# A change to a kernel

A Trainium2 kernel in raw Bass. Each change is traced through the code before it is run; then its result is given, and at the end why.

## The inputs

From the reference program:

~~~python
D_MODEL = 1024
BATCH = 1
SEQ = 256
DEPTH = 1
MEM_LEN = 256
EPS = 1e-5
GLA_HEADS = 4
GLA_WIDTH_V = D_MODEL // 2
GLA_DV = GLA_WIDTH_V // GLA_HEADS
GLA_DK = GLA_DV // 2
GLA_WIDTH_K = GLA_HEADS * GLA_DK
GLA_GATE_RANK = 16
GLA_TAU = 16.0
GLA_CHUNK = 64
SGU_WIDTH = D_MODEL // 2
SGU_GROUPS = 4
SGU_GROUP_DIM = SGU_WIDTH // SGU_GROUPS
SGU_CHUNK = 128
N_BRANCH = 2
OFF_Q = 0
OFF_K = OFF_Q + GLA_WIDTH_K
OFF_V = OFF_K + GLA_WIDTH_K
OFF_R = OFF_V + GLA_WIDTH_V
OFF_A = OFF_R + GLA_WIDTH_V
OFF_U = OFF_A + GLA_GATE_RANK
OFF_SV = OFF_U + SGU_WIDTH
OFF_G = OFF_SV + SGU_WIDTH
IN_COLS = OFF_G + N_BRANCH * D_MODEL
XATTN_HEADS = 4
XATTN_DH = D_MODEL // XATTN_HEADS
N_EXPERTS = 32
TOP_K = 4
D_FF_EXPERT = D_MODEL
SWIGLU_ALPHA = 1.702
SWIGLU_LIMIT = 7.0
MOE_BLOCK = 128
kernel_name = 'hybrid_gla_sgu_xattn_moe_layer'
_drawn_inputs = setup_inputs
def setup_inputs(seed: int = 0) -> dict:
    key = jax.random.key(seed)
    keys = iter(jax.random.split(key, 40))
    f32 = jnp.float32
    def nrm(shape, scale):
        return jax.random.normal(next(keys), shape, f32) * scale
    L = DEPTH
    return {
        'x': nrm((BATCH, SEQ, D_MODEL), 1.0),
        'mem': nrm((BATCH, MEM_LEN, D_MODEL), 1.0),
        'norm_mix_g': 1.0 + nrm((L, D_MODEL), 0.02),
        'w_in': nrm((L, D_MODEL, IN_COLS), D_MODEL ** -0.5),
        'gla_w_a2': nrm((L, GLA_GATE_RANK, GLA_WIDTH_K), GLA_GATE_RANK ** -0.5),
        'gla_b_a': nrm((L, GLA_WIDTH_K), 0.1),
        'gla_out_g': 1.0 + nrm((L, GLA_WIDTH_V), 0.02),
        'sgu_norm_g': 1.0 + nrm((L, SGU_WIDTH), 0.02),
        'sgu_norm_b': nrm((L, SGU_WIDTH), 0.02),
        'sgu_w': nrm((L, SGU_GROUPS, SGU_CHUNK, SGU_CHUNK), SGU_CHUNK ** -0.5),
        'sgu_b': 1.0 + nrm((L, SGU_GROUPS, SGU_CHUNK), 0.1),
        'w_proj_a': nrm((L, GLA_WIDTH_V, D_MODEL), GLA_WIDTH_V ** -0.5),
        'w_proj_b': nrm((L, SGU_WIDTH, D_MODEL), SGU_WIDTH ** -0.5),
        'w_mix_out': nrm((L, D_MODEL, D_MODEL), D_MODEL ** -0.5),
        'norm_x_g': 1.0 + nrm((L, D_MODEL), 0.02),
        'norm_mem_g': 1.0 + nrm((L, D_MODEL), 0.02),
        'w_xq': nrm((L, D_MODEL, D_MODEL), D_MODEL ** -0.5),
        'w_xk': nrm((L, D_MODEL, D_MODEL), D_MODEL ** -0.5),
        'w_xv': nrm((L, D_MODEL, D_MODEL), D_MODEL ** -0.5),
        'w_xo': nrm((L, D_MODEL, D_MODEL), D_MODEL ** -0.5),
        'norm_ffn_g': 1.0 + nrm((L, D_MODEL), 0.02),
        'w_router': nrm((L, D_MODEL, N_EXPERTS), D_MODEL ** -0.5),
        'b_router': nrm((L, N_EXPERTS), 0.01),
        'w_e1': nrm((L, N_EXPERTS, D_MODEL, 2 * D_FF_EXPERT), D_MODEL ** -0.5),
        'b_e1': nrm((L, N_EXPERTS, 2 * D_FF_EXPERT), 0.01),
        'w_e2': nrm((L, N_EXPERTS, D_FF_EXPERT, D_MODEL), D_FF_EXPERT ** -0.5),
        'b_e2': nrm((L, N_EXPERTS, D_MODEL), 0.01),
        'norm_final_g': 1.0 + nrm((D_MODEL,), 0.02),
    }
def setup_inputs(seed=0):
    import zlib
    import numpy as np
    out = dict(_drawn_inputs(seed))
    spreads = {}
    factors = {'sgu_norm_g': 2.738,
     'sgu_norm_b': 3.291,
     'norm_x_g': 5.209,
     'norm_mem_g': 3.605,
     'b_e1': 32.356,
     'b_e2': 37.381,
     'norm_final_g': 9.697,
     'norm_ffn_g': 4.334,
     'b_router': 8.0}
    for name, (base, spread) in spreads.items():
        noise = np.random.default_rng([zlib.crc32(name.encode()), seed]).standard_normal(out[name].shape)
        drawn = base * np.exp(spread * noise) if base else spread * noise
        out[name] = jnp.asarray(drawn.astype(out[name].dtype))
    for name, factor in factors.items():
        out[name] = (out[name] * factor).astype(out[name].dtype)
    return out
~~~

## The kernel

This version passes the check below. Parts that the changes do not touch are left out, as marked.

~~~python
from contextlib import ExitStack
import concourse.bass as bass
from concourse import mybir
P = 128
F32 = mybir.dt.float32
F32R = mybir.dt.float32r
I32 = mybir.dt.int32
U32 = mybir.dt.uint32
ALU = mybir.AluOpType
ACT = mybir.ActivationFunctionType
AX = mybir.AxisListType.X
EPS = 1e-5
T = 256
TT = T // P
D = 1024
DC = D // P
HALF = 512
# ... lines 18 to 20 left out
SGU_G = 4
XH, XDH = 4, 256
N_EXP, TOPK, LIMIT, ALPHA = 32, 4, 7.0, 1.702
SLOTS = 64
ROUNDS = T // SLOTS
VEXP = ROUNDS * N_EXP
# ... lines 27 to 31 left out
HALF_CHUNK = 2 * D
CHUNK = 2 * HALF_CHUNK
# ... lines 34 to 37 left out
FIRST_EXPERTS, UNROLL, LAST_EXPERTS = 4, 2, 2
ENDS = FIRST_EXPERTS + LAST_EXPERTS
# ... lines 40 to 43 left out
LAST_HALVED = [(LAST_EXPERTS - 1) * CHUNKS + c for c in range(W1_CHUNKS - 1, CHUNKS)]
# ... lines 45 to 48 left out
COLUMNS = VEXP + 2
assert ENDS + MAX_LOOPS * UNROLL + 2 <= COLUMNS
assert UNROLL * CHUNKS % N_CHUNK_SLOTS == 0
LOADS_PER_SLOT = UNROLL * CHUNKS // N_CHUNK_SLOTS
PIECES = ["qk", "v", "r", "sv", "u", "ga0", "ga1", "gb0", "gb1", "pa", "pb", "xk0", "xk1",
          "mx0", "mx1", "xv0", "xv1", "xq0", "xq1", "xo0", "xo1"]
LAST_USE = {"qk": "k", "v": "v1", "r": "r1", "sv": "sv1", "u": "u1", "ga0": "ga10", "ga1": "ga11",
            "gb0": "gb10", "gb1": "gb11", "pa": "ya11", "pb": "yb11", "xk0": "kT1", "xk1": "kT3",
# ... lines 57 to 63 stand in the diff
    return [prefix + g for g in TN]
GROUPS = (["vecs"] + each("xT") + ["aL", "q", "k", "la", "v0", "v1", "r0", "r1", "sv0", "sv1", "wsT", "u0", "u1",
                                   "att0", "att1", "koT"] + each("memT")
# ... lines 67 to 72 left out
          + ["x200", "x210", "x201", "hf00", "hf10", "x211", "hf01", "lg0", "lg1", "pos0", "pos1", "hf11", "gT"])
HIGH_BY_SCALAR = ["xT10", "xT01", "xT11", "memT01", "memT11", "oT0", "oT1", "sboT0", "sboT1", "mT00", "mT01", "mT10", "mT11", "hT01", "hT11",
                  "ao0", "ao1", "ao2", "ao3"]
HIGH_BY_VECTOR = ["xT00", "memT00", "memT10", "hT00", "hT10"]
INDEX = {g: n for n, g in enumerate(GROUPS)}
N_BANKS = 8
# ... lines 79 to 87 stand in the diff
assert [bank_of(g) for g in SUM_BANK_BEFORE] == SUM_BANKS
assert all(INDEX[g] + N_BANKS > INDEX["gT"] for g in SUM_BANK_BEFORE)
def use_of(group):
    return INDEX[group] // N_BANKS + 1
def layer_program(nc, a, out):
    with ExitStack() as ctx:
        def sb(name, shape, dt=F32):
            return ctx.enter_context(nc.sbuf_tensor(name, shape, dt))
        def sem(name):
            return ctx.enter_context(nc.semaphore(name))
        ps = ctx.enter_context(nc.psum_tensor("ps", [P, N_BANKS, HALF], F32))
        raw = sb("raw", [P, N_RAW_SLOTS * PIECE_HALF])
        with ExitStack() as early:
            def early_sb(name, shape):
                return early.enter_context(nc.sbuf_tensor(name, shape, F32R))
# ... lines 103 to 106 left out
        with ExitStack() as early:
            def early_sb(name, shape, dt=F32):
                return early.enter_context(nc.sbuf_tensor(name, shape, dt))
# ... lines 110 to 122 left out
        free_slot = sb("free_slot", [P, CHUNK])
        with ExitStack() as early:
            def early_sb(name, shape, dt=F32):
                return early.enter_context(nc.sbuf_tensor(name, shape, dt))
# ... lines 127 to 130 left out
            scan_keep = early_sb("scan_keep", [P, T])
            keep_att = early_sb("keep_att", [P, P])
            vec_rows = early_sb("vec_rows", [38, P])
        b1_parts = ctx.enter_context(nc.sbuf_tensor("b1_parts", [P, D], F32R))
        pick_e = ctx.enter_context(nc.sbuf_tensor("pick_e", [P, P], F32R))
        pick = sb("pick", [P, COLUMNS])
        same_half = sb("same_half", [P, P])
        normed = sb("normed", [P, TT, D])
# ... lines 139 to 145 stand in the diff
        stat = sb("stat", [P, 192])
        G_MIX, G_X, G_MEM, B_A, B_SGU, G_FFN = 0, 8, 16, 24, 26, 30
        N_X, N_MEM, N_X1, N_X2, N_OUT, EPS_COL = 128, 136, 144, 152, 160, 191
# ... lines 149 to 155 stand in the diff
        def cut(v, *dims):
            if len(dims) == 2:
                return v.rearrange("p (a b) -> p a b", a=dims[0])
            return v.rearrange("p (a b c) -> p a b c", a=dims[0], b=dims[1])
        z = cut(carve(512), 2, T)
        lns = cut(carve(512), 2, T)
        cum = cut(carve(512), 2, T)
        ec = cut(carve(512), 2, T)
# ... lines 164 to 171 left out
        at[0] = LAST_SLOT
# ... lines 173 to 179 left out
        w_sgu = cut(sgu_vectors[:, 2 * WV:3 * WV], SGU_G, P)
        w_sguT = cut(sgu_vectors[:, 3 * WV:4 * WV], SGU_G, P)
        o_rows = cut(shared[:, 0:1024], TT, WV)
        oT, sboT = hT[:, :, 0:4, :], hT[:, :, 4:8, :]
        sq_o = cut(shared[:, 1024:2048], TT, WV)
        at[0] = 0
        kT = cut(carve(2048), DC, T)
# ... lines 187 to 216 stand in the diff
        raw_full = [sem(f"raw_full{b}") for b in range(N_RAW_SLOTS)]
        chunk_full = [sem(f"chunk_full{b}") for b in range(N_CHUNK_SLOTS)]
        names = """high_made low_made first_half_used wa_split high_by_scalar high_by_vector x_in0 x_in1 mem_in
            small_in wa_in wa2_in wsgu_in gsgu_in wr_in gffn_in gfin_in b1_in b2_in out_sent ident_made
            consts_made diag_made x1_ss x2_ss f_ss wsgu_masked x_sq x_std x_rstd mem_sq
            mem_std mem_rstd mem_normed z_abs z_exp z_ln logs_made cum_made cum_exp cum_neg_exp cum_diff
# ... lines 223 to 232 stand in the diff
        def raw_half(n):
            k = n % N_RAW_SLOTS
            return raw[:, k * PIECE_HALF:(k + 1) * PIECE_HALF]
# ... lines 236 to 239 left out
        def split_used(eng, m):
            if m % 2 == 0:
                eng.wait_ge(s["first_half_used"], m // 2 + 1)
            else:
                filled(eng, LAST_USE[PIECES[m // 2]])
        def late_slot(n):
            return late[:, n * CHUNK:(n + 1) * CHUNK]
        def raw_slot(n):
            return raw[:, n * CHUNK:(n + 1) * CHUNK]
# ... lines 249 to 255 stand in the diff
        def slot_of(c, step_is_first):
            return (c if step_is_first else FIRST_CHUNKS + c) % N_CHUNK_SLOTS
        def w1_part(c, i, step_is_first):
            return chunk_slots[slot_of(c, step_is_first)][:, i * HALF_CHUNK:(i + 1) * HALF_CHUNK]
        def w2_part(c, i, step_is_first):
            return chunk_slots[slot_of(c, step_is_first)][:, i * D:(i + 1) * D]
        g_final = chunk_slots[2][:, 0:D]
        def bank(group):
            return ps[:, bank_of(group), :]
        def filled(eng, group):
            eng.wait_ge(bank_filled[bank_of(group)], use_of(group))
        def emptied(eng, group):
            eng.wait_ge(bank_emptied[bank_of(group)], use_of(group))
        w_in = a["w_in"]
        def piece_source(name):
            def cols(w, lo):
# ... lines 272 to 281 left out
        def _(sp):
# ... lines 283 to 297 left out
            def load_chunk(c, e, step_is_first=False):
                slot = slot_of(c, step_is_first)
                sp.dma_start(chunk_slots[slot], chunk_source(c, e)).then_inc(chunk_full[slot], 16)
            def load_half_chunk(c, e, half, step_is_first=False):
                slot, cols = slot_of(c, step_is_first), slice(half * HALF_CHUNK, (half + 1) * HALF_CHUNK)
                done = chunk_full[slot] if step_is_first or half == 0 else s[f"last_half{LAST_HALVED.index(c)}"]
                sp.dma_start(chunk_slots[slot][:, cols], chunk_source(c, e)[:, cols]).then_inc(done, 16)
# ... lines 305 to 327 left out
            for n in range(N_RAW_SLOTS, HALVES):
# ... lines 329 to 337 left out
                if n == 2 * PIECES.index("xk0"):
                    filled(sp, "o1")
                    for q in range(4):
                        cols = a["b_e1"][0].rearrange("e (h j n) -> e h j n", h=2, j=2)[:, :, q // 2, :]
# ... lines 342 to 381 left out
            sp.wait_ge(s["trips_made"], 1)
# ... lines 383 to 400 left out
            sp.dma_start(g_final, a["norm_final_g"].rearrange("(a d) -> a d", a=1).to_broadcast([P, D])).then_inc(
                s["gfin_in"], 16)
            out_rows = out[0].rearrange("(t p) d -> p t d", p=P)
            for t in range(TT):
                sp.wait_ge(s["f_made"], t + 1)
                sp.dma_start(out_rows[:, t, 0:HALF], normed[:, t, 0:HALF]).then_inc(s["out_sent"], 16)
            sp.wait_ge(s["out_sent"], 64)
        @block.gpsimd
        def _(pool):
            g = nc.gpsimd
            g.memset(ident[:], 0.0).then_inc(s["ident_made"], 1)
            pool.wait_ge(s["ident_made"], 1)
            g.affine_select(out=ident[:], in_=ident[:], compare_op=ALU.not_equal, fill=1.0, base=0,
                            pattern=[[-1, P]], channel_multiplier=1).then_inc(s["ident_made"], 1)
            g.memset(eps, EPS).then_inc(s["ident_made"], 1)
            def low_part(m):
                pool.wait_ge(s["high_made"], m + 1)
                high, low = (pair(m)[:, i].rearrange("p c n -> p (c n)") for i in range(2))
                g.tensor_tensor(low, raw_half(m), high, ALU.subtract).then_inc(s["low_made"], 1)
# ... lines 420 to 427 left out
            g.affine_select(out=upper[:], in_=ones[:], compare_op=ALU.is_ge, fill=0.0, base=-1,
                            pattern=[[1, P]], channel_multiplier=-1)
            g.affine_select(out=keep_att[:], in_=ones[:], compare_op=ALU.is_ge, fill=0.0, base=0,
# ... lines 431 to 436 stand in the diff
            g.memset(keep_att[0:64, 64:128], 0.0).then_inc(s["consts_made"], 1)
            g.tensor_copy(ones_r[:], ones[:])
            g.tensor_copy(upper_r[:], upper[:]).then_inc(s["consts_made"], 1)
            low_part(0)
            low_part(1)
            for m in range(2, HALVES):
                if m == 2 * PIECES.index("u"):
                    pool.wait_ge(s["wsgu_in"], 16)
                    g.affine_select(out=w_sgu, in_=w_sgu, compare_op=ALU.is_ge, fill=0.0, base=0,
                                    pattern=[[0, SGU_G], [-1, P]], channel_multiplier=1).then_inc(s["wsgu_masked"], 1)
                low_part(m)
                if m == 2 * PIECES.index("xk0") + 1:
                    for tn in TN:
# ... lines 450 to 453 left out
                        g.tensor_tensor(normed[:, t, c], normed[:, t, c], side[:, t, c], ALU.add).then_inc(s["mixed"], 1)
        @block.scalar
        def _(sc):
# ... lines 457 to 463 left out
            def squares(src, scratch, col, done):
                for t in range(TT):
                    A.activation(scratch[:, t, :], src[:, t, :], ACT.Square,
                                 accum_out=stat[:, col + t:col + t + 1]).then_inc(s[done], 1)
            def root(dst, src, width, ready, need, done):
                sc.wait_ge(s[ready], need)
                A.activation(dst, src, ACT.Sqrt, scale=1.0 / width, bias=eps).then_inc(s[done], 1)
            def half_squares(name, col, t, n, scratch):
                c = slice(n * HALF, (n + 1) * HALF)
                A.activation(scratch[:, t, c], rows[:, t, c], ACT.Square,
                             accum_out=stat[:, col + 2 * t + n:col + 2 * t + n + 1]).then_inc(s[name + "_sq"], 1)
            def copy_out(group, dst):
                filled(sc, group)
                A.activation(dst, bank(group)[0:dst.shape[0], :].rearrange("p (a b) -> p a b", a=dst.shape[1])
                             if len(dst.shape) == 3 else bank(group), ACT.Copy).then_inc(
# ... lines 479 to 622 left out
            def soft(h):
                sc.wait_ge(s["s_max"], h + 1)
                for t in range(TT):
                    A.activation(probs[:, h, t, :], bank(f"sc{h}")[:, t * T:(t + 1) * T], ACT.Exp,
                                 bias=stat[:, 32 + 2 * h + t:33 + 2 * h + t],
                                 accum_out=stat[:, 48 + 2 * h + t:49 + 2 * h + t]).then_inc(s["s_exp"], 1)
            def normalise(h):
# ... lines 630 to 633 left out
                last.then_inc(bank_emptied[bank_of(f"sc{h}")], 1)
# ... lines 635 to 653 left out
            def x2_root(t):
                sc.wait_ge(s["x2_sq"], 3 + t)
                sc.wait_ge(s["x2_ss"], 2)
                A.activation(stat[:, N_X2 + 6 + t:N_X2 + 7 + t], stat[:, N_X2 + 2 * t + 1:N_X2 + 2 * t + 2], ACT.Sqrt,
                             scale=1.0 / D, bias=stat[:, N_X2 + 4 + t:N_X2 + 5 + t]).then_inc(s["x2_std"], 1)
# ... lines 659 to 672 left out
            for t in range(TT):
                sc.wait_ge(s["top_neg"], t + 1)
                A.activation(stat[:, 80 + 4 * t:84 + 4 * t], stat[:, 64 + 8 * t:68 + 8 * t], ACT.Exp,
                             bias=stat[:, 60 + t:61 + t], accum_out=stat[:, 88 + t:89 + t]).then_inc(s["gate_exp"], 1)
            def copy_gathered(need):
                sc.wait_ge(s["gather_filled"], need)
                by_part = gathered.rearrange("s (b i p) -> s b p i", b=W1_CHUNKS // 2, i=W1_SUB)
                in_rows = ps[:, GATHER_BANK, :].rearrange("s (b p i) -> s b p i", b=W1_CHUNKS // 2, i=W1_SUB)
                A.activation(by_part, in_rows, ACT.Copy).then_inc(s["gather_copied"], 1)
            A.preload_act_table(ACT.Sigmoid)
# ... lines 683 to 691 stand in the diff
                                 ps[:, ACT_BANKS[h], 0:2 * P].rearrange("p (a b) -> p a b", a=2), ACT.Copy).then_inc(
                        s["actT_made"], 1)
# ... lines 694 to 700 stand in the diff
            n = sc.value_load(trips[0:1, 0:1], min_val=MIN_LOOPS, max_val=MAX_LOOPS)
            with sc.Fori(0, n) as i:
                A.preload_act_table(ACT.Sigmoid)
                for k in range(UNROLL):
                    expert(i * UNROLL + (FIRST_EXPERTS + k))
            for k in range(LAST_EXPERTS):
# ... lines 707 to 713 stand in the diff
                sc.wait_ge(s["f_ss"], t + 1)
                sc.wait_ge(s["f_sq"], 2 * t + 2)
                A.activation(stat[:, N_OUT + 6 + t:N_OUT + 7 + t], stat[:, N_OUT + 2 * t:N_OUT + 2 * t + 1], ACT.Sqrt,
                             scale=1.0 / D, bias=stat[:, N_OUT + 4 + t:N_OUT + 5 + t]).then_inc(s["f_std"], 1)
# ... lines 718 to 721 left out
            for t in range(TT):
                sc.wait_ge(s["f_rstd"], t + 1)
# ... lines 724 to 727 left out
                sc.dma_start(out[0].rearrange("(t p) d -> p t d", p=P)[:, t, HALF:D], normed[:, t, HALF:D]).then_inc(
                    s["out_sent"], 16)
        @block.vector
        def _(ve):
            V = nc.vector
            def inv(col, n, std, done, need=1):
                ve.wait_ge(s[std], need)
                V.reciprocal(stat[:, col:col + n], stat[:, col:col + n]).then_inc(s[done], 1)
            def norm_tile(name, col, t, dst, done, squared, gain=None):
                ve.wait_ge(s[name + "_sq"], squared)
                ss = stat[:, col + 4 + t:col + 5 + t]
                V.tensor_tensor(ss, stat[:, col + 2 * t:col + 2 * t + 1], stat[:, col + 2 * t + 1:col + 2 * t + 2],
                                ALU.add).then_inc(s[name + "_ss"], 1)
                inv(col + 4 + t, 1, name + "_std", name + "_rstd", t + 1)
                ve.wait_ge(s[name + "_rstd"], t + 1)
                for n in range(2):
# ... lines 744 to 748 left out
                    ins.then_inc(s[done], 1)
            def copy_out(group, dst):
                filled(ve, group)
                V.tensor_copy(dst, bank(group).rearrange("p (a b) -> p a b", a=dst.shape[1])
                              if len(dst.shape) == 3 else bank(group)).then_inc(bank_emptied[bank_of(group)], 1)
            def plain_T(prefix, t, k, dst):
                copy_out(f"{prefix}{t}{k}", dst[:, 4 * k:4 * k + 4, t * P:(t + 1) * P])
            def low_of(group, dst, high):
                ve.wait_ge(s["high_by_scalar"], HIGH_BY_SCALAR.index(group) + 1)
                V.tensor_tensor(dst, bank(group).rearrange("p (a b) -> p a b", a=dst.shape[1]), high,
                                ALU.subtract).then_inc(bank_emptied[bank_of(group)], 1)
# ... lines 760 to 866 left out
            for n in range(3):
# ... lines 868 to 880 left out
                last.then_inc(bank_emptied[bank_of(f"kv{n}")], 1)
            for t in range(TT):
# ... lines 883 to 888 left out
                last.then_inc(bank_emptied[bank_of(f"mix{t}")], 1)
            for t in range(TT):
                ve.wait_ge(s["o_sq"], t + 1)
                V.tensor_reduce(stat[:, 16 + 4 * t:20 + 4 * t], sq_o[:, t, :].rearrange("p (h e) -> p h e", h=GLA_H),
                                AX, ALU.add).then_inc(s["o_ss"], 1)
            inv(16, 8, "o_std", "o_rstd")
            ve.wait_ge(s["o_rstd"], 1)
            for t in range(TT):
                V.tensor_tensor(o_rows[:, t, :].rearrange("p (h e) -> p h e", h=GLA_H),
                                bank(f"o{t}").rearrange("p (h e) -> p h e", h=GLA_H),
                                stat[:, 16 + 4 * t:20 + 4 * t].unsqueeze(2).to_broadcast([P, GLA_H, GLA_DV]),
                                ALU.mult).then_inc(bank_emptied[bank_of(f"o{t}")], 1)
            ve.wait_ge(s["r_gate"], 2)
            for t in range(TT):
                emptied(ve, f"o{t}")
                V.tensor_tensor(o_rows[:, t, :], o_rows[:, t, :], gate_r[:, t, :], ALU.mult).then_inc(s["o_made"], 1)
# ... lines 905 to 908 left out
            for g in TN:
# ... lines 910 to 913 left out
                V.tensor_tensor(normed[:, t, c], bank("ya" + g), normed[:, t, c], ALU.mult).then_inc(
                    bank_emptied[bank_of("ya" + g)], 1)
            for g in TN:
# ... lines 917 to 920 left out
                V.tensor_tensor(side[:, t, c], bank("yb" + g), side[:, t, c], ALU.mult).then_inc(
                    bank_emptied[bank_of("yb" + g)], 1)
# ... lines 923 to 925 left out
                low_of("mT" + g, dst[:, 1], dst[:, 0])
            for q in range(4):
                e = slice(N_EXP * q, N_EXP * (q + 1))
# ... lines 929 to 934 stand in the diff
                last = V.memset(same_half[h, 64 - 64 * q:128 - 64 * q], 0.0)
            last.then_inc(s["pick_made"], 1)
            ve.wait_ge(s["wr_in"], 32)
            V.tensor_tensor(wr[:], wr[:], vecs[:, G_FFN:G_FFN + DC].unsqueeze(2).to_broadcast([P, DC, N_EXP]),
                            ALU.mult).then_inc(s["wr_scaled"], 1)
            ve.wait_ge(s["b1_in"], 64)
            V.tensor_copy(b1_parts[:], b1_rows).then_inc(s["b1_high"], 1)
            ve.wait_ge(s["b1_high"], 1)
# ... lines 943 to 945 left out
            last.then_inc(s["b1_split"], 1)
            def add_rows(name, t, n):
                group, c = f"{name}{t}{n}", slice(n * HALF, (n + 1) * HALF)
                filled(ve, group)
                V.tensor_tensor(rows[:, t, c], bank(group), rows[:, t, c], ALU.add).then_inc(
# ... lines 951 to 979 left out
            ve.wait_ge(s["pick_made"], 1)
            V.tensor_scalar(pick_e[:], same_half[:], pick[:, 0:1], None, ALU.mult).then_inc(s["pick_e_made"], 1)
# ... lines 982 to 1015 left out
            def place(t):
                filled(ve, f"pos{t}")
                made = V.scalar_tensor_tensor(table[:, t, 0:N_EXP], bank(f"pos{t}")[:, 0:N_EXP], 1.0, mask[:, t, :],
# ... lines 1019 to 1022 left out
                else:
                    made.then_inc(s["pos_masked"], 1)
                    ve.wait_ge(s["pos_masked"], 1)
                V.tensor_scalar(take[:, t, :], slot_iota[:], table[:, t, 0:1], None, ALU.is_equal).then_inc(
# ... lines 1027 to 1037 left out
            V.tensor_reduce(stat[:, 92:93], bank("pos1")[:, N_EXP:2 * N_EXP], AX, ALU.max).then_inc(
# ... lines 1039 to 1042 left out
            last.then_inc(s["table_made"], 1)
            def make_take(v):
                for t in range(TT):
                    last = V.tensor_scalar(take[:, t, :], slot_iota[:], table[:, t, bass.ds(v, 1)], None, ALU.is_equal)
                last.then_inc(s["take_made"], 1)
# ... lines 1048 to 1051 left out
            for t in range(TT):
                ve.wait_ge(s["gate_rec"], t + 1)
                V.tensor_scalar(gate4[:, t, :], gate4[:, t, :], stat[:, 90 + t:91 + t], None,
                                ALU.mult).then_inc(s["gate_made"], 1)
            for t in range(TT):
                ve.wait_ge(s["gate_made"], t + 1)
                V.tensor_tensor(eq[:, t], eq[:, t], gate4[:, t, :].unsqueeze(2).to_broadcast([P, TOPK, N_EXP]),
                                ALU.mult).then_inc(s["geq_made"], 1)
            ve.wait_ge(s["geq_made"], 2)
            V.tensor_reduce(gates[:, :, 0:N_EXP], eq.rearrange("p t k e -> p t e k"), AX, ALU.add).then_inc(
# ... lines 1062 to 1067 left out
            ve.wait_ge(s["table_made"], 1)
            emptied(ve, "pos1")
            V.tensor_scalar(stat[0:1, 100:100 + ROUNDS - 1], slot_iota[0:1, 0:ROUNDS - 1], float(SLOTS), stat[0:1, 92:93],
                            ALU.mult, ALU.is_lt).then_inc(s["cnt_sum"], 1)
            ve.wait_ge(s["cnt_sum"], 1)
# ... lines 1073 to 1080 stand in the diff
                return v.rearrange("s (p i) -> s p i", i=W2_SUB)
            def scale_gathered_T(need):
                ve.wait_ge(s["xeT_filled"], need)
                V.tensor_tensor(xeT.rearrange("p q (j s) -> p q j s", j=2),
# ... lines 1085 to 1090 stand in the diff
                        s["pick_e_made"], 1)
                if is_first:
                    ve.wait_ge(s["xeT_filled"], 1)
                elif not is_last:
# ... lines 1095 to 1114 stand in the diff
                if is_last:
                    linear_half()
                    gated_half()
# ... lines 1118 to 1120 left out
                ve.wait_ge(s["lin_made"], v + 1)
                ve.wait_ge(s["gated"], v + 1)
                for h in range(2):
                    i = slice(2 * h, 2 * h + 2)
                    V.scalar_tensor_tensor(act_by_part[:, :, i], in_rows(lin)[:, :, i], LIMIT + 1.0,
                                           in_rows(sig)[:, :, i], ALU.min, ALU.mult).then_inc(s["act_made"], 1)
# ... lines 1127 to 1131 left out
            ve.wait_ge(s["trips_made"], 1)
            n = ve.value_load(trips[0:1, 0:1], min_val=MIN_LOOPS, max_val=MAX_LOOPS)
            with ve.Fori(0, n) as i:
                for k in range(UNROLL):
# ... lines 1136 to 1141 stand in the diff
                                ALU.mult, ALU.add).then_inc(s["f_ss"], 1)
            def out_weighted(t):
                ve.wait_ge(s["f_sq"], 2 * t + 1)
                V.tensor_tensor(normed[:, t, HALF:D], ps[:, SUM_BANKS[2 * t + 1], :], g_final[:, HALF:D], ALU.mult).then_inc(
                    s["f_weighted"], 1)
            def out_rows(t):
                inv(N_OUT + 6 + t, 1, "f_std", "f_rstd", t + 1)
                ve.wait_ge(s["f_rstd"], t + 1)
                V.scalar_tensor_tensor(normed[:, t, 0:HALF], ps[:, SUM_BANKS[2 * t], :], stat[:, N_OUT + 6 + t:N_OUT + 7 + t],
                                       g_final[:, 0:HALF], ALU.mult, ALU.mult).then_inc(s["f_made"], 1)
# ... lines 1152 to 1159 left out
        def _(pe):
            M = nc.tensor
            def start_group(group):
                if INDEX[group] >= N_BANKS:
                    pe.wait_ge(bank_emptied[bank_of(group)], use_of(group) - 1)
            def end_group(ins, group):
                ins.then_inc(bank_filled[bank_of(group)], 1)
            def transposes(group, blocks):
                start_group(group)
                for n, (src, rows_) in enumerate(blocks):
                    w = src.shape[0]
                    last = M.transpose(bank(group)[0:rows_, n * w:(n + 1) * w], src, ident[0:w, 0:w])
                end_group(last, group)
# ... lines 1173 to 1207 left out
            def features_half(groups, name, half, rhs, made=None):
# ... lines 1209 to 1213 left out
                for n, group in enumerate(groups):
                    if half == 0:
                        start_group(group)
                    for i in range(2):
                        f = 2 * n + i
                        for b, a in PART_PRODUCTS:
                            for c in range(DC // 2):
                                first = half == 0 and i + a + b + c == 0
                                final = half == 1 and i == 1 and b == 1 and c == DC // 2 - 1
                                last = M.matmul(bank(group)[:, i * T:(i + 1) * T], w[:, b, c, f * P:(f + 1) * P],
                                                rhs[:, a, half * (DC // 2) + c, :], start=first, stop=final,
                                                skip_group_check=True)
# ... lines 1226 to 1252 left out
            for half in range(2):
                w = pair(2 * PIECES.index("qk") + half)
                for b, a in PART_PRODUCTS:
# ... lines 1256 to 1263 left out
                    for n, group in enumerate(["q", "k"]):
                        if half + a + b == 0:
                            start_group(group)
                        for i in range(2):
                            f = 2 * n + i
                            for c in range(DC // 2):
                                last = M.matmul(bank(group)[:, i * T:(i + 1) * T], w[:, b, c, f * P:(f + 1) * P],
                                                hT[:, a, half * (DC // 2) + c, :], start=half + i + a + b + c == 0,
                                                stop=half == 1 and i == 1 and b == 1 and c == DC // 2 - 1,
                                                skip_group_check=True)
# ... lines 1274 to 1467 left out
            def count(group, col, l, t, start, stop):
                return M.matmul(bank(group)[:, col * N_EXP:(col + 1) * N_EXP], l[:], mask[:, t, :], start=start, stop=stop,
                                skip_group_check=True)
# ... lines 1471 to 1477 left out
            def seed(k, done=None):
# ... lines 1479 to 1481 left out
                last = M.matmul(ps[:, SUM_BANKS[k], :], ident[:], rows[:, t, n * HALF:(n + 1) * HALF], start=True, stop=True,
                                skip_group_check=True)
# ... lines 1484 to 1489 left out
            def gather_rows(t):
                for j in range(2):
                    last = M.matmul(ps[64 * j:64 * j + 64, GATHER_BANK, :], take[:, t, :],
                                    normed[:, t, j * HALF:(j + 1) * HALF], start=t == 0, stop=t == 1,
                                    skip_group_check=True)
# ... lines 1495 to 1503 left out
            pe.wait_ge(bank_emptied[GATHER_BANK], GATHER_BANK_USES)
# ... lines 1505 to 1517 left out
            pe.wait_ge(s["take_made"], 1)
            first_gather(1).then_inc(s["xeT_filled"], 1)
            def gather(t, need_take):
                if t == 0:
                    pe.wait_ge(s["take_made"], need_take)
                    gather_rows(0)
                else:
                    gather_rows(1).then_inc(s["gather_filled"], 1)
            def gather_T(need_copy):
                pe.wait_ge(s["gather_copied"], need_copy)
                for q in range(4):
                    last = M.transpose(ps[:, GATHER_BANK, q * P:(q + 1) * P], gathered[:, q * P:(q + 1) * P], ident[:])
                last.then_inc(s["xeT_filled"], 1)
            def output_biases():
                for k in range(4):
                    t, j, q = k // 2, k % 2, slice(N_EXP * k, N_EXP * (k + 1))
                    last = M.matmul(ps[:, SUM_BANKS[k], :], gateT[q, t * P:(t + 1) * P], b2[q, j * HALF:(j + 1) * HALF],
                                    start=False, stop=True, skip_group_check=True)
                last.then_inc(s["sums_begun"], 1)
            def chunk_arrived(i, c, step_is_first):
                turn = c if step_is_first else FIRST_CHUNKS + c
                slot = turn % N_CHUNK_SLOTS
                loads = turn // N_CHUNK_SLOTS + 1 + sum(h % N_CHUNK_SLOTS == slot and h <= turn for h in HALVED_LOADS)
                pe.wait_ge(chunk_full[slot], 16 * loads if step_is_first else i * (16 * LOADS_PER_SLOT) + 16 * loads)
# ... lines 1542 to 1555 stand in the diff
                for h in range(2):
                    M.matmul(ps[:, HIDDEN_BANKS[h], :], pick_e[:], b1_parts[:, h * HALF:(h + 1) * HALF],
                             start=True, stop=False, skip_group_check=True)
                if step_is_first and k == 0:
                    idle_products(2)
                pe.wait_ge(s["xeT_made"], v + 1)
                def returned_in_halves(c):
                    return step_is_first and k == 0 and N_CHUNK_SLOTS + c in HALVED_RETURNS
                for c in range(W1_CHUNKS):
# ... lines 1565 to 1570 left out
                    for part, h in in_order:
# ... lines 1572 to 1574 left out
                        for j in range(2):
                            last = M.matmul(ps[64 * j:64 * j + 64, HIDDEN_BANKS[h], :],
                                            xeT[:, c % 2 * W1_SUB + part, j0:j0 + SLOTS],
                                            w[:, h * D + j * HALF:h * D + (j + 1) * HALF], start=False,
                                            stop=c == W1_CHUNKS - 1 and part == W1_SUB - 1, skip_group_check=True)
                        if c == W1_CHUNKS - 1 and h == 0 and part == W1_SUB - 1:
                            last.then_inc(s["gate_filled"], 1)
                        if returned_in_halves(c) and (part, h) == (0, 1):
                            last.then_inc(s["first_half_used"], 1)
# ... lines 1584 to 1603 stand in the diff
                    pe.wait_ge(s["act_made"], v * 2 + (h + 1))
                    for q in range(2):
                        last = M.transpose(ps[:, ACT_BANKS[h], q * P:(q + 1) * P],
                                           act[:, (2 * h + q) * P:(2 * h + q + 1) * P], ident[:])
                    last.then_inc(s["actT_filled"], 1)
                pe.wait_ge(s["actT_made"], v * 2 + 1)
                for c in range(W2_CHUNKS):
# ... lines 1611 to 1614 left out
                    for part in range(W2_SUB):
                        if is_last and part == W2_SUB // 2:
                            last_half_arrived(c2)
                        if c == 0 and part == 2:
                            pe.wait_ge(s["actT_made"], v * 2 + 2)
# ... lines 1620 to 1626 left out
                    last.then_inc(s["chunk_used"] if c < W2_CHUNKS - 1 else s["y_filled"], 1)
            pe.wait_ge(s["b1_split"], 1)
# ... lines 1629 to 1631 left out
            pe.wait_ge(s["trips_made"], 1)
# ... lines 1633 to 1653 left out
~~~

## The check

Each version is built for the chip and then run in the instruction-level simulator with its race detector on. The run must end, and the outputs must be finite and agree with the reference within bounds. A version can fail by a data race, a semaphore race, a deadlock, NaN or inf, wrong values, a read of memory that it has not written, or a refusal by the build. The simulator fills memory that was never written with NaN and refuses most reads of bytes that still belong to an earlier tile.

## Change 1, to the kernel above

~~~diff
--- before.py
+++ after.py
@@ -57,7 +57,7 @@
             "mx0": "x110", "mx1": "x111", "xv0": "vm10", "xv1": "vm11", "xq0": "xq1", "xq1": "xq3",
             "xo0": "x210", "xo1": "x211"}
 TN = ["00", "01", "10", "11"]
-MIDDLE = 3840
+MIDDLE = 3848
 LAST_SLOT = CHUNK + MIDDLE
 SHARED = LAST_SLOT + CHUNK
 def each(prefix):
@@ -79,9 +79,9 @@
 def bank_of(group):
     return INDEX[group] % N_BANKS
 BASE = bank_of("gT")
-PUT_BANK, Y_BANK, GATHER_BANK = BASE, BASE, (BASE + 5) % N_BANKS
+PLACE_BANK, Y_BANK, GATHER_BANK = BASE, BASE, (BASE + 5) % N_BANKS
 HIDDEN_BANKS = [(BASE + 6) % N_BANKS, (BASE + 7) % N_BANKS]
-ACT_BANKS = [PUT_BANK, HIDDEN_BANKS[1]]
+ACT_BANKS = [PLACE_BANK, HIDDEN_BANKS[1]]
 GATHER_BANK_USES = sum(n % N_BANKS == GATHER_BANK for n in range(INDEX["gT"]))
 SUM_BANKS = [(BASE + 2) % N_BANKS, (BASE + 3) % N_BANKS, (BASE + 1) % N_BANKS, (BASE + 4) % N_BANKS]
 SUM_BANK_BEFORE = ["hf01", "lg0", "x211", "lg1"]
@@ -139,7 +139,16 @@
         extra = sb("extra", [P, CHUNK])
         side = extra[:, 0:HALF_CHUNK].rearrange("p (t d) -> p t d", t=TT)
         sgu_vectors = extra[:, HALF_CHUNK:CHUNK]
-        shared = sb("shared", [P, SHARED])
+        shared = sb("shared", [P, CHUNK])
+        with ExitStack() as early:
+            def early_sb(name, shape, dt=F32R):
+                return early.enter_context(nc.sbuf_tensor(name, shape, dt))
+            y_parts = early_sb("y_parts", [P, 2, HALF])
+            early_sb("beside_parts", [P, 3 * HALF], F32)
+            expert_rows = early_sb("expert_rows", [P, 2 * T])
+            putT = early_sb("putT", [P, TT, P])
+        middle = sb("middle", [P, MIDDLE])
+        last_slot = sb("last_slot", [P, CHUNK])
         ident = sb("ident", [P, P])
         slot_iota = sb("slot_iota", [P, SLOTS])
         g_ffn = sb("g_ffn", [P, 4 * 2])
@@ -149,7 +158,8 @@
         eps = stat[:, EPS_COL:EPS_COL + 1]
         at = [0]
         def carve(cols, p=P):
-            v = shared[0:p, at[0]:at[0] + cols]
+            lo, tensor = next((lo, x) for lo, x in ((LAST_SLOT, last_slot), (CHUNK, middle), (0, shared)) if at[0] >= lo)
+            v = tensor[0:p, at[0] - lo:at[0] - lo + cols]
             at[0] += cols
             assert at[0] <= SHARED, at[0]
             return v
@@ -187,30 +197,32 @@
         vm = cut(carve(2048), TT, D)
         assert at[0] == CHUNK
         probs = carve(4 * 512).rearrange("p (h t m) -> p h t m", h=XH, t=TT)
-        b1_rows = shared[:, at[0]:at[0] + D]
+        b1_rows = middle[:, at[0] - CHUNK:at[0] - CHUNK + D]
         probsT = carve(2 * 512).rearrange("p (b m t) -> p b m t", b=2, m=2)
         assert at[0] <= LAST_SLOT
         side_T = normed[:].rearrange("p t d -> p (t d)").rearrange("p (c t) -> p c t", c=DC)
         at[0] = CHUNK
-        sums_T = shared[:, at[0]:at[0] + DC * T].rearrange("p (c t) -> p c t", c=DC)
+        sums_T = middle[:, 0:DC * T].rearrange("p (c t) -> p c t", c=DC)
         glu = carve(HALF)
         lin = carve(HALF)
         sig = carve(HALF)
-        act, y_rows, gathered = glu, lin, sig
-        gateT = shared[:, at[0]:at[0] + T]
+        act, gathered = glu, sig
+        gateT = middle[:, at[0] - CHUNK:at[0] - CHUNK + T]
         actT = cut(carve(HALF), 4, P)
         assert at[0] == CHUNK + DC * T
-        eq = shared[:, at[0]:at[0] + TT * TOPK * N_EXP].rearrange("p (t k e) -> p t k e", t=TT, k=TOPK)
-        lg = cut(shared[:, at[0] + TT * TOPK * N_EXP:at[0] + TT * (TOPK + 1) * N_EXP], TT, N_EXP)
+        in_eq, in_lg = DC * T, DC * T + TT * TOPK * N_EXP
+        eq = middle[:, in_eq:in_lg].rearrange("p (t k e) -> p t k e", t=TT, k=TOPK)
+        lg = cut(middle[:, in_lg:in_lg + TT * N_EXP], TT, N_EXP)
         xeT = cut(carve(HALF), 4, P)
-        put = carve(TT * 2 * SLOTS).rearrange("p (t j s) -> p t j s", t=TT, j=2)
-        putT = cut(carve(TT * P), TT, P)
+        assert at[0] == CHUNK + 5 * HALF
+        gates = cut(middle[:, 5 * HALF:5 * HALF + TT * COLUMNS], TT, COLUMNS)
+        at[0] += 2 * T + TT * P
         take = cut(carve(TT * SLOTS), TT, SLOTS)
         table = cut(carve(TT * COLUMNS), TT, COLUMNS)
-        gates = cut(carve(TT * COLUMNS), TT, COLUMNS)
+        slot_of_row = carve(VEXP)
+        slot_gate = stat[:, 106:107]
         assert at[0] <= LAST_SLOT
         squares_of = [glu, sig, actT.rearrange("p a b -> p (a b)"), xeT.rearrange("p a b -> p (a b)")]
-        last_slot = shared[:, LAST_SLOT:SHARED]
         trips = sb("trips", [1, 1], I32)
         bank_filled = [sem(f"bank_filled{b}") for b in range(N_BANKS)]
         bank_emptied = [sem(f"bank_emptied{b}") for b in range(N_BANKS)]
@@ -223,10 +235,9 @@
             rest_exp keys_made r_sig r_gate sv_stat sv_mv sv_std sv_rstd sv_g sv_normed o_sq o_ss o_std o_rstd
             o_made mixed x1_sq x1_std x1_rstd x1_normed s_max s_exp s_rec x2_sq x2_std x2_rstd x2_normed
             top_made idx_made top_neg gate_exp gate_rec gate_made eq_made mask_made geq_made gate_table
-            pos_masked table_made cnt_sum cnt_mul trips_made pick_made take_made put_made pick_e_made
-            gather_filled gather_copied xeT_filled xeT_made glu_made sig_made lin_made act_made putT_filled
-            putT_made actT_filled actT_made y_filled y_copied sum_made0 sum_made1 sum_made2
-            sum_made3 sums_begun chunk_used b1_high b1_split f_sq f_std f_rstd
+            pos_masked table_made cnt_sum trips_made pick_made take_made put_made pick_e_made
+            gather_filled gather_copied xeT_filled xeT_made glu_made sig_made lin_made act_made place_filled
+            rows_high rows_made slot_gate_made actT_filled actT_made y_filled y_high y_low sums_made sums_begun chunk_used b1_high b1_split f_sq f_std f_rstd
             last_half0 last_half1 last_half2 f_made wr_scaled first_take0 gate_filled gated f_made_too f_weighted x2_normed_too""".split()
         s = {n: sem(n) for n in names}
         block = ctx.enter_context(nc.Block())
@@ -249,7 +260,7 @@
         HALVES = 2 * len(PIECES)
         pair_order = [m % N_PAIR_SLOTS for m in range(HALVES - N_PAIR_SLOTS, HALVES)]
         hT_slot, memT_slot = N_PAIR_SLOTS, N_PAIR_SLOTS + 1
-        chunk_slots = ([free_slot[:], last_slot, extra[:], late_slot(memT_slot), shared[:, 0:CHUNK], raw_slot(1), raw_slot(0)]
+        chunk_slots = ([free_slot[:], last_slot[:], extra[:], late_slot(memT_slot), shared[:], raw_slot(1), raw_slot(0)]
                        + [late_slot(q) for q in pair_order] + [late_slot(hT_slot), after_rows[:]])
         assert len(chunk_slots) == N_CHUNK_SLOTS and 2 * PIECE_HALF == CHUNK == 2 * DC * T
         assert (HALVES - N_RAW_SLOTS) % N_RAW_SLOTS == 2
@@ -431,6 +442,8 @@
                             pattern=[[1, P]], channel_multiplier=-1)
             g.iota(slot_iota[:], pattern=[[1, SLOTS]], base=1, channel_multiplier=0,
                    allow_small_or_imprecise_dtypes=True)
+            g.iota(slot_of_row, pattern=[[SLOTS, ROUNDS], [0, N_EXP]], base=1, channel_multiplier=1,
+                   allow_small_or_imprecise_dtypes=True)
             g.iota(exp_iota[:], pattern=[[1, N_EXP]], base=0, channel_multiplier=0,
                    allow_small_or_imprecise_dtypes=True).then_inc(s["consts_made"], 1)
             pool.wait_ge(s["consts_made"], 2)
@@ -683,9 +696,6 @@
             def expert(v, is_last=False):
                 sc.wait_ge(s["glu_made"], v + 1)
                 A.activation(sig, glu, ACT.Sigmoid, scale=ALPHA).then_inc(s["sig_made"], 1)
-                sc.wait_ge(s["putT_filled"], v + 1)
-                A.activation(putT, ps[:, PUT_BANK, 0:TT * P].rearrange("p (a b) -> p a b", a=TT), ACT.Copy).then_inc(
-                    s["putT_made"], 1)
                 for h in range(2):
                     sc.wait_ge(s["actT_filled"], v * 2 + (h + 1))
                     A.activation(actT[:, 2 * h:2 * h + 2, :],
@@ -694,7 +704,7 @@
                 if not is_last:
                     copy_gathered(v + 1)
                 sc.wait_ge(s["y_filled"], v + 1)
-                A.activation(y_rows, ps[:, Y_BANK, :], ACT.Copy).then_inc(s["y_copied"], 1)
+                A.activation(y_parts[:, 0, :], ps[:, Y_BANK, :], ACT.Copy).then_inc(s["y_high"], 1)
             for k in range(FIRST_EXPERTS):
                 expert(k)
             sc.wait_ge(s["trips_made"], 1)
@@ -707,7 +717,7 @@
                 expert(n * UNROLL + (FIRST_EXPERTS + k), is_last=k == LAST_EXPERTS - 1)
             A.preload_act_table(ACT.Sqrt)
             def out_squares(k):
-                sc.wait_ge(s[f"sum_made{k}"], 1)
+                sc.wait_ge(s["sums_made"], k + 1)
                 A.activation(squares_of[k], ps[:, SUM_BANKS[k], :], ACT.Square,
                              accum_out=stat[:, N_OUT + k:N_OUT + k + 1]).then_inc(s["f_sq"], 1)
             def out_root(t):
@@ -929,6 +939,7 @@
                 V.tensor_copy(pick[e, 0:VEXP].rearrange("p (r e) -> p r e", r=ROUNDS),
                               ident[e, e].unsqueeze(1).to_broadcast([N_EXP, ROUNDS, N_EXP]))
             V.memset(pick[:, VEXP:COLUMNS], 0.0)
+            V.tensor_scalar(slot_of_row[64:128, :], slot_of_row[64:128, :], -float(SLOTS), None, ALU.add)
             for q in range(2):
                 h = slice(64 * q, 64 * q + 64)
                 V.memset(same_half[h, h], 1.0)
@@ -1073,8 +1084,8 @@
             V.tensor_reduce(stat[0:1, 104:105], stat[0:1, 100:100 + ROUNDS - 1], AX, ALU.add).then_inc(s["cnt_sum"], 1)
             ve.wait_ge(s["cnt_sum"], 2)
             V.tensor_scalar(stat[0:1, 105:106], stat[0:1, 104:105], float(LOOPS_A_ROUND), float(MIN_LOOPS), ALU.mult,
-                            ALU.add).then_inc(s["cnt_mul"], 1)
-            ve.wait_ge(s["cnt_mul"], 1)
+                            ALU.add).then_inc(s["cnt_sum"], 1)
+            ve.wait_ge(s["cnt_sum"], 3)
             V.tensor_copy(trips[0:1, 0:1], stat[0:1, 105:106]).then_inc(s["trips_made"], 1)
             act_by_part = act.rearrange("s (i p) -> s p i", i=W2_SUB)
             def in_rows(v):
@@ -1085,6 +1096,27 @@
                                 ps[:, GATHER_BANK, :].rearrange("p (q j s) -> p q j s", q=4, j=2),
                                 g_ffn[:].rearrange("p (j q) -> p q j", j=2).unsqueeze(3).to_broadcast([P, 4, 2, SLOTS]),
                                 ALU.mult).then_inc(s["xeT_made"], 1)
+            def rows_of_experts():
+                filled(ve, "gT")
+                by_gate, by_place = bank("gT")[:, 0:T], bank("gT")[:, T:2 * T]
+                V.tensor_copy(gateT, by_gate)
+                V.tensor_copy(expert_rows[:, T:2 * T], by_gate).then_inc(s["rows_high"], 1)
+                for q in range(4):
+                    e = slice(N_EXP * q, N_EXP * (q + 1))
+                    if q % 2 == 0:
+                        V.tensor_scalar(expert_rows[e, 0:T], by_place[e], float(SLOTS * q), None, ALU.add)
+                    else:
+                        V.tensor_scalar(expert_rows[e, 0:T], by_place[e], 0.0, None, ALU.mult)
+                ve.wait_ge(s["rows_high"], 1)
+                for q in (1, 3):
+                    e = slice(N_EXP * q, N_EXP * (q + 1))
+                    last = V.tensor_tensor(expert_rows[e, T:2 * T], by_gate[e], expert_rows[e, T:2 * T], ALU.subtract)
+                    if q == 1:
+                        last.then_inc(s["rows_made"], 1)
+                last.then_inc(bank_emptied[bank_of("gT")], 1)
+            def low_result(done):
+                ve.wait_ge(s["y_high"], done)
+                V.tensor_tensor(y_parts[:, 1, :], ps[:, Y_BANK, :], y_parts[:, 0, :], ALU.subtract).then_inc(s["y_low"], 1)
             def expert(v, is_first=False, is_last=False):
                 if not is_first:
                     V.tensor_scalar(pick_e[:], same_half[:], pick[:, bass.ds(v, 1)], None, ALU.mult).then_inc(
@@ -1095,20 +1127,24 @@
                     ve.wait_ge(s["gather_filled"], v)
                 if not is_last:
                     make_take(v + 1)
-                for t in range(TT):
-                    last = V.tensor_scalar(put[:, t], slot_iota[:].unsqueeze(1).to_broadcast([P, 2, SLOTS]),
-                                           table[:, t, bass.ds(v, 1)], gates[:, t, bass.ds(v, 1)],
-                                           ALU.is_equal, ALU.mult)
-                last.then_inc(s["put_made"], 1)
                 if is_first:
-                    filled(ve, "gT")
-                    V.tensor_copy(gateT, bank("gT")[:, 0:T]).then_inc(bank_emptied[bank_of("gT")], 1)
+                    rows_of_experts()
+                else:
+                    low_result(v)
+                ve.wait_ge(s["place_filled"], v + 1)
+                place_row, gate_row = (ps[:, PLACE_BANK, n * T:(n + 1) * T] for n in range(2))
+                V.tensor_scalar(putT[:].rearrange("p t r -> p (t r)"), place_row, slot_of_row[:, bass.ds(v, 1)], None,
+                                ALU.is_equal).then_inc(s["put_made"], 1)
+                ve.wait_ge(s["put_made"], v + 1)
+                V.scalar_tensor_tensor(gate_row, gate_row, 1.0, putT[:].rearrange("p t r -> p (t r)"), ALU.mult, ALU.mult,
+                                       accum_out=slot_gate).then_inc(s["slot_gate_made"], 1)
                 ve.wait_ge(s["gate_filled"], v + 1)
                 V.tensor_scalar(glu, ps[:, HIDDEN_BANKS[0], :], LIMIT, None, ALU.min).then_inc(s["glu_made"], 1)
                 def gated_half():
                     ve.wait_ge(s["glu_made"], v + 1)
                     ve.wait_ge(s["sig_made"], v + 1)
-                    V.tensor_tensor(sig, glu, sig, ALU.mult).then_inc(s["gated"], 1)
+                    ve.wait_ge(s["slot_gate_made"], v + 1)
+                    V.scalar_tensor_tensor(sig, glu, slot_gate, sig, ALU.mult, ALU.mult).then_inc(s["gated"], 1)
                 def linear_half():
                     ve.wait_ge(s["chunk_used"], v * (CHUNKS - 1) + W1_CHUNKS)
                     V.tensor_scalar(lin, ps[:, HIDDEN_BANKS[1], :], -LIMIT, 1.0, ALU.max, ALU.add).then_inc(s["lin_made"], 1)
@@ -1136,6 +1172,7 @@
                     expert(i * UNROLL + (FIRST_EXPERTS + k))
             for k in range(LAST_EXPERTS):
                 expert(n * UNROLL + (FIRST_EXPERTS + k), is_last=k == LAST_EXPERTS - 1)
+            low_result(n * UNROLL + ENDS)
             def out_bias(t):
                 ve.wait_ge(s["f_sq"], 2 * t + 1)
                 V.tensor_scalar(stat[:, N_OUT + 4 + t:N_OUT + 5 + t], stat[:, N_OUT + 2 * t + 1:N_OUT + 2 * t + 2], 1.0 / D, EPS,
@@ -1542,14 +1579,18 @@
             def last_half_arrived(c):
                 pe.wait_ge(s[f"last_half{LAST_HALVED.index(c)}"], 16)
             def scatter(experts, is_last=False):
-                pe.wait_ge(s["y_copied"], experts)
-                for t in range(TT):
-                    for j in range(2):
-                        q, k = slice(64 * j, 64 * j + 64), 2 * t + j
-                        last = M.matmul(ps[:, SUM_BANKS[k], :], putT[q, t, :], y_rows[q, :], start=False, stop=True,
-                                        skip_group_check=True)
-                        if is_last:
-                            last.then_inc(s[f"sum_made{k}"], 1)
+                for part, made in enumerate(("y_high", "y_low")):
+                    pe.wait_ge(s[made], experts)
+                    for t in range(TT):
+                        for j in range(2):
+                            q, k = slice(64 * j, 64 * j + 64), 2 * t + j
+                            last = M.matmul(ps[:, SUM_BANKS[k], :], putT[q, t, :], y_parts[q, part, :], start=False,
+                                            stop=True, skip_group_check=True)
+                            if is_last and part == 1:
+                                last.then_inc(s["sums_made"], 1)
+            def place_rows():
+                M.matmul(ps[:, PLACE_BANK, :], pick_e[:], expert_rows[:], start=True, stop=True,
+                         skip_group_check=True).then_inc(s["place_filled"], 1)
             def expert(i, k, step_is_first=False, is_last=False):
                 v = k if step_is_first else i * UNROLL + (FIRST_EXPERTS + k)
                 pe.wait_ge(s["pick_e_made"], v + 1)
@@ -1584,20 +1625,18 @@
                     last.then_inc(s["chunk_used"], 1)
                     if c == 0 and not (step_is_first and k == 0):
                         scatter(v)
+                        place_rows()
                     elif c == 0:
                         pe.wait_ge(s["gate_table"], 2)
-                        transposes("gT", [(gates[:, t, 0:VEXP], VEXP) for t in range(TT)])
+                        transposes("gT", [(x[:, t, 0:VEXP], VEXP) for x in (gates, table) for t in range(TT)])
                     elif c == 1 and step_is_first and k == 0:
                         emptied(pe, "gT")
                         pe.wait_ge(s["b2_in"], 64)
                         output_biases()
-                pe.wait_ge(s["put_made"], v + 1)
-                for t in range(TT):
-                    last = M.transpose(ps[:, PUT_BANK, t * P:(t + 1) * P], put[:, t].rearrange("p j s -> p (j s)"), ident[:])
-                last.then_inc(s["putT_filled"], 1)
+                        pe.wait_ge(s["rows_made"], 1)
+                        place_rows()
                 if not is_last:
                     gather(0, v + 2)
-                pe.wait_ge(s["putT_made"], v + 1)
                 for h in range(2):
                     if h == 1 and not is_last:
                         gather(1, v + 2)
~~~

### Trace

**Step 1. The hunks in order.**
- `MIDDLE` goes from 3840 to 3848. `PUT_BANK` becomes `PLACE_BANK`.
- `shared` is split into `shared`, `middle` and `last_slot`. An early stack lays `y_parts`, `beside_parts`, `expert_rows` and `putT` beneath `middle`. `carve` picks one of three tensors.
- `gates` moves, `put` goes, and `slot_of_row` (128 columns) and `slot_gate` (stat column 106) are new.
- Semaphores: eight leave, seven enter.
- Pool gains an iota. Scalar loses the putT copy and writes `y_parts[:, 0]`.
- Vector adjusts `slot_of_row`, gains `rows_of_experts` and `low_result`, and folds the gate into `sig`.
- TensorE gets a two-part scatter, `place_rows` and four gT transposes.

**Step 2. The layout of `middle`.** glu is 0:512, lin 512:1024, sig 1024:1536, actT 1536:2048, xeT 2048:2560, gates 2560:2820. The skip is 512+256, so take is 3328:3456, table 3456:3716, slot_of_row 3716:3844. The limit is 3848, so the assert holds. Underneath, y_parts is 0:1024, beside 1024:2560, expert_rows 2560:3072, putT 3072:3328. These end exactly where take starts.

**Step 3. Does `gates` land inside its own source `eq`?** `TT * TOPK * N_EXP` is 2·4·32 = 256, so eq is 2048:2304 and lg is 2304:2368. The reduction into 2560 onward overlaps neither.

**Step 4. expert_rows over gates.** `rows_of_experts` starts with `filled(ve, "gT")`, signalled by the last transpose, so gates has been read before the first write to expert_rows. No later printed line reads gates; the old `put` lines that did are removed.

**Step 5. Contents of gT.** Columns 0:256 hold gates transposed, 256:512 the table, on 128 rows r·32+e. `n * w:(n + 1) * w` slices fill 4·128 = 512 columns, one bank. The transposes wait `gate_table` 2; table is written earlier on Vector, before `table_made`. Vector's increments come later in its strict FIFO.

**Step 6. Algebra of the rows.** `pick_e` column m selects rows e of quadrants 0 and 1 for m<64, and of 2 and 3 for m≥64. The place part is quadrant 0 as is, quadrant 1 times 0, quadrant 2 plus 128, quadrant 3 times 0. The old comparison of `slot_iota` (1 to 64) with `table[:, t, v]` implies table falls by 64 per round; the lines that write it are left out. Under that, both halves recover the undivided place. An unrouted token gives 0 and matches no slot. `slot_of_row` is 64r+1+m, less 64 on the upper half, so v=0 gives 1..64 on both halves and v=127 (r=3) gives 193..256. The gate is the high part from the even quadrant plus the low part from the odd one, equal if the rounds carry the same gate; that copy is left out too.

**Step 7. Can `place_rows` read half-written rows?** `rows_made` comes on q=1, before the q=3 subtraction. TensorE first does `emptied(pe, "gT")`, and that increment is on q=3. Both waits precede the first product. The subtraction reads the high parts after `ve.wait_ge(s["rows_high"], 1)`.

**Step 8. Bank BASE across an expert.** For v=0: gT, emptied, place_rows, `place_filled` 1. Vector reads the place row, then reads and rewrites gate_row, then later increments `act_made`, on which the act transposes into `ACT_BANKS[0]` wait. Scalar copies, `actT_made` admits the Y products, `y_filled` admits Scalar's copy, `y_high` admits Vector's subtraction. In the next expert TensorE waits y_high and y_low before place_rows. No two engines touch the bank together. The rewrite is fp32, with one PSUM tensor and one SBUF tensor, as the Trainium skill's PSUM page requires.

**Step 9. y_parts aliases act and lin.** Scalar overwrites act's columns after `y_filled`, hence after the act transposes. Vector writes the low part over lin, already consumed. New glu and lin come after `place_filled` v+1, which is issued behind the scatter; the TensorE page states that matmuls complete in program order. putT's overwrite is held by the same wait, as is `pick_e`'s, one expert later.

**Step 10. Could the loop wait in a circle?** Expert 0: Vector makes take 1, waits gT; TensorE supplies it at c=0, waits at c=1 for its emptying, then issues place_rows. Expert 1: Vector waits y_high 1, which needs only expert 0's y_filled, then place_filled 2. TensorE at c=0 waits y_low 1, already issued before that Vector wait. At middle v=20 the counts are 20, 20 and 21. Scalar is free of the removed putT waits, and TensorE's matching wait is removed. The tail issues `low_result(n * UNROLL + ENDS)`, the total of experts; the final scatter call is left out.

**Step 11. Final squares.** `out_squares(0)` writes glu, which is y_parts' high part. `sums_made` rises only with part 1, after all four high products. Counts 1..4 follow k=0..3, so bank k is complete at k+1.

**Step 12. slot_gate.** Its reader waits `slot_gate_made` v+1, and the accumulating instruction first waits `put_made` v+1. Each output row is scaled before the linear W2 product, while the biases still use gateT. Empty slots sum to 0. gateT overlies actT, and the biases are issued before expert 0's act transposes. Printed lines give stat 100:106 to the counters; any hidden use of 106 is unseen.

**Step 13. slot_of_row's life.** Pool writes it before the exp_iota increment. Vector's in-place adjustment precedes `pick_made`, awaited before the experts. Vector's earlier wait on consts_made is in left-out lines. The assert bounds v at 127, within 128 columns. Whether the early carves after `ec` reach columns 3716:3840 of middle, or straddle a tensor edge, stands in left-out lines; this is the one open place.

**Step 14. Operands.** Both scatter operands and both place operands are fp32r and written as such. Vector slices start at partitions 0, 32, 64 and 96. Growth is 32 bytes a partition, and the semaphore count falls by one.

**Step 15. Weighing.** No printed line leads to a failure. The riskiest new access is the y_parts, putT and expert_rows aliasing under `middle`, closed for y_parts by the `y_filled`, `y_high`, `place_filled` and `sums_made` waits, for putT by the `place_filled` wait and for expert_rows by `filled(ve, "gT")`. The residual risk is an early buffer over slot_of_row, which would show as a race or wrong values. The forecast is a pass.

Verdict before the run: it passes the check (chance of passing: 77 in 100).

### Result

The version passed the check. It also gave the right result on a Trainium2 chip.

## Why change 1 passed

A near version failed with a data race:

~~~text
RaceCondition: Serialization hazard (Pool instruction with Q7 core 4 writing SBUF partitions 64-79 then Pool instruction with Q7 core 0 writing SBUF partitions 64-79): the earlier instruction is Pool instruction #18 and engine Pool is only synchronized with Pool instructions through #14 when the current instruction issues; two Q7 cores both reading, or both writing, the same 16 SBUF partitions at the same time can corrupt data and hang the Pool engine (seen on trn2 hardware). Make the Pool engine wait for the earlier instruction's completion before it issues the current one.
Earlier instruction:
[cut]
~~~

From that version to this one:

~~~diff
--- before.py
+++ after.py
@@ -443,7 +443,6 @@
             g.iota(slot_iota[:], pattern=[[1, SLOTS]], base=1, channel_multiplier=0,
                    allow_small_or_imprecise_dtypes=True)
-            for h in range(2):
-                g.iota(slot_of_row[64 * h:64 * h + 64, :], pattern=[[SLOTS, ROUNDS], [0, N_EXP]], base=1,
-                       channel_multiplier=1, allow_small_or_imprecise_dtypes=True)
+            g.iota(slot_of_row, pattern=[[SLOTS, ROUNDS], [0, N_EXP]], base=1, channel_multiplier=1,
+                   allow_small_or_imprecise_dtypes=True)
             g.iota(exp_iota[:], pattern=[[1, N_EXP]], base=0, channel_multiplier=0,
                    allow_small_or_imprecise_dtypes=True).then_inc(s["consts_made"], 1)
@@ -941,4 +940,5 @@
                               ident[e, e].unsqueeze(1).to_broadcast([N_EXP, ROUNDS, N_EXP]))
             V.memset(pick[:, VEXP:COLUMNS], 0.0)
+            V.tensor_scalar(slot_of_row[64:128, :], slot_of_row[64:128, :], -float(SLOTS), None, ALU.add)
             for q in range(2):
                 h = slice(64 * q, 64 * q + 64)
~~~

The place most easily broken is the new `slot_of_row` table, whose upper 64 rows need values 64 lower than a plain iota gives. The near version made it with two iotas, the second writing `slot_of_row[64 * h:64 * h + 64, :]`. Pool cores are counted from the operand's start partition, so for `h` = 1 core 0 writes partitions 64-79. A start-0 instruction over 128 partitions has core 4 writing there. The message names that pair, with the earlier one as Pool instruction #18 and Pool synchronized only through #14. The earlier one is likely `slot_iota` or a neighbouring full-width write; its listing is cut. Different tensors do not help: the rule, stated by the message, concerns the same 16 partitions. The GPSIMD page adds that consecutive Pool instructions are no barrier between cores.

The passing version uses `g.iota(slot_of_row, ...)` from partition 0, so each core keeps its own partitions. Vector then applies `-float(SLOTS)` to `slot_of_row[64:128, :]`, giving 64r+1 to 64r+64 on both halves. The wait ordering Vector behind Pool is in left-out lines, and the clean race-detector run covers it. The aliasing under `middle` holds by `place_filled`, by `y_filled` for Scalar's write over `act`, by `y_high` for Vector's write over `lin`, by `sums_made` for the final squares over `glu`, and by `filled(ve, "gT")`.

The trace in hindsight. The forecast was right. Steps 8 to 11 carried it: the shared bank, the aliased buffers and the wait counts. The totals of steps 1 and 2 also recount correctly (eight semaphores out and seven in, 3844 of 3848 columns). Step 6 checked the values of `slot_of_row` and step 13 its order against Vector, but neither asked which Pool cores write which partitions, the risk the near version hit. Step 13 is false in "this is the one open place": step 6 also rested on unseen table and gate copies, step 10 on the unseen final scatter call, step 12 on unseen uses of stat column 106, and step 13 itself on Vector's unseen wait on `consts_made`. The pass, on the simulator and the chip, shows no failure from any of these, nor from the early carves.

To carry over. When a change adds a Pool compute instruction whose operand starts at a nonzero partition, map its cores from that start and check that a wait or an explicit drain on Pool covers any earlier Pool instruction in which a different core also reads, or also writes, the same 16 partitions (both reading, or both writing), even in another tensor.
